# A change to a kernel

A Trainium2 kernel in Tile. Each change is traced through the code before it is run; then its result is given, and at the end why.

## The inputs

From the reference program:

~~~python
D_MODEL = 2048
BATCH = 1
SEQ = 256
DEPTH = 1
HEAD_DIM = 128
SB_HEADS = 6
SB_BLOCK = 128
DIL_GROUPS = ((128, 1), (512, 4), (2048, 16))
DIL_HEADS_PER_GROUP = 2
DIL_HEADS = DIL_HEADS_PER_GROUP * len(DIL_GROUPS)
GLA_HEADS = 4
GLA_DK = 128
GLA_DV = 256
GLA_GATE_RANK = 16
GLA_GATE_TAU = 16.0
GLA_CHUNK = 64
N_BRANCH = 3
D_FF = -(-8 * D_MODEL // (3 * 256)) * 256
N_MOD = 6
EPS = 1e-6
SB_W = SB_HEADS * HEAD_DIM
DIL_W = DIL_HEADS * HEAD_DIM
DIL_OUT_W = DIL_HEADS_PER_GROUP * HEAD_DIM
GLA_QK_W = GLA_HEADS * GLA_DK
GLA_V_W = GLA_HEADS * GLA_DV
IN_SPLITS = (SB_W, SB_W, SB_W, DIL_W, DIL_W, DIL_W, GLA_QK_W, GLA_QK_W, GLA_V_W, GLA_V_W, GLA_GATE_RANK, N_BRANCH * D_MODEL)
IN_WIDTH = sum(IN_SPLITS)
kernel_name = "hybrid_sb_dilated_gla_adaln_block"
_drawn_inputs = setup_inputs
def setup_inputs(seed: int = 0) -> dict:
    key = jax.random.key(seed)
    ks = jax.random.split(key, 20)
    L, D = DEPTH, D_MODEL
    def normal(k, shape, scale):
        return jax.random.normal(k, shape, jnp.float32) * scale
    return {
        "x": normal(ks[0], (BATCH, SEQ, D), 1.0),
        "c": normal(ks[1], (BATCH, D), 1.0),
        "w_ada": normal(ks[2], (L, D, N_MOD * D), 0.5 * D ** -0.5),
        "b_ada": normal(ks[3], (L, N_MOD * D), 0.02),
        "norm1_gain": 1.0 + normal(ks[4], (L, D), 0.02),
        "norm2_gain": 1.0 + normal(ks[5], (L, D), 0.02),
        "w_in": normal(ks[6], (L, D, IN_WIDTH), D ** -0.5),
        "sb_q_gain": 1.0 + normal(ks[7], (L, HEAD_DIM), 0.02),
        "sb_k_gain": 1.0 + normal(ks[8], (L, HEAD_DIM), 0.02),
        "dil_q_gain": 1.0 + normal(ks[9], (L, HEAD_DIM), 0.02),
        "dil_k_gain": 1.0 + normal(ks[10], (L, HEAD_DIM), 0.02),
        "w_gla_a": normal(ks[11], (L, GLA_GATE_RANK, GLA_QK_W), GLA_GATE_RANK ** -0.5),
        "b_gla_a": normal(ks[12], (L, GLA_QK_W), 0.02),
        "gla_out_gain": 1.0 + normal(ks[13], (L, GLA_DV), 0.02),
        "w_br_sb": normal(ks[14], (L, SB_W, D), SB_W ** -0.5),
        "w_br_dil": normal(ks[15], (L, DIL_OUT_W, D), DIL_OUT_W ** -0.5),
        "w_br_gla": normal(ks[16], (L, GLA_V_W, D), GLA_V_W ** -0.5),
        "w_out": normal(ks[17], (L, D, D), D ** -0.5),
        "w_ffn_in": normal(ks[18], (L, D, 2 * D_FF), D ** -0.5),
        "w_ffn_out": normal(ks[19], (L, D_FF, D), D_FF ** -0.5),
    }
def setup_inputs(seed=0):
    import zlib
    import numpy as np
    out = dict(_drawn_inputs(seed))
    spreads = {}
    factors = {'norm1_gain': 8.0,
     'norm2_gain': 8.0,
     'sb_q_gain': 28.673,
     'sb_k_gain': 30.827,
     'dil_q_gain': 8.0,
     'dil_k_gain': 8.0,
     'w_gla_a': 2.965,
     'b_gla_a': 41.957,
     'gla_out_gain': 8.0}
    for name, (base, spread) in spreads.items():
        noise = np.random.default_rng([zlib.crc32(name.encode()), seed]).standard_normal(out[name].shape)
        drawn = base * np.exp(spread * noise) if base else spread * noise
        out[name] = __import__('jax').numpy.asarray(drawn.astype(out[name].dtype))
    for name, factor in factors.items():
        out[name] = (out[name] * factor).astype(out[name].dtype)
    return out
~~~

## The kernel

This version passes the check below. Parts that the changes do not touch are left out, as marked.

~~~python
from contextlib import ExitStack, contextmanager, nullcontext
import numpy as np
import concourse.bass as bass
import concourse.tile as tile
from concourse import mybir
from concourse.masks import make_identity
from concourse._compat import with_exitstack
F32 = mybir.dt.float32
F32R = mybir.dt.float32r
U8 = mybir.dt.uint8
AF = mybir.ActivationFunctionType
ALU = mybir.AluOpType
AX = mybir.AxisListType
P = 128
T = 256
NT = T // P
D = 2048
KC = D // P
DFF = 5632
NB = 512
EPS = 1e-6
COL_A = 7680
COL_G = 7696
N_SB = 6
N_DIL = 6
N_GLA = 4
SEG_SHIFT1, SEG_SCALE1, SEG_GATE1, SEG_SHIFT2, SEG_SCALE2, SEG_GATE2 = range(6)
RATE_IN, RATE_MID, RATE_FFN = 0.8, 0.6, 0.65
RATE_OUT = 2.0
DEFER = 4
AHEAD = 4000
WARM = (22, 38, 13)
FIN = 13
GROUPS = ((0, 3), (3, 7), (7, 11), (11, 16))
GLA_LEVELS = (1, 2, 4, 8, 16, 32, 64)
NFF = 11
N2_AT = (10, 11)
FAST = range(1, 8)
PAIRS = ((0, 0), (1, 0), (6, 1), (2, 0), (7, 1), (3, 0), (4, 0), (5, 0))
RANK = 16
ROW_N1, ROW_N2, ROW_SBQ, ROW_SBK, ROW_DILQ, ROW_DILK, ROW_GB, ROW_GG = 16, 32, 48, 49, 50, 51, 52, 56
def shape_constants():
    i = np.arange(P)
    low = (i[:, None] > i[None, :]).astype(np.float32)
    bias = np.where(i[:, None] < i[None, :], 0.0, -1e30).astype(np.float32)
# ... lines 46 to 49 left out
    for window, dil in ((128, 1), (512, 4), (2048, 16)):
        ok = (delta >= 0) & (delta % dil == 0) & (delta <= window)
        dist.append(np.where(ok, delta, 1e30).astype(np.float32))
    dist = np.stack(dist, axis=1)
    masks = []
    for lv in GLA_LEVELS:
        seg = (i[:, None] // (2 * lv)) == (i[None, :] // (2 * lv))
        masks.append(seg & ((i[:, None] // lv) % 2 == 0) & ((i[None, :] // lv) % 2 == 1))
    masks.append(i[:, None] == i[None, :])
    masks = np.stack(masks, axis=1).astype(np.float32)
    return {"k_low": low, "k_bias": bias, "k_dist": dist, "k_lvl": masks}
@with_exitstack
def trunk(ctx: ExitStack, tc: tile.TileContext, I, out):
    nc = tc.nc
    const = ctx.enter_context(tc.tile_pool(name="const", bufs=1))
    slot = ctx.enter_context(tc.tile_pool(name="slot", bufs=1))
    wp = ctx.enter_context(tc.tile_pool(name="wp", bufs=4))
    sp = ctx.enter_context(tc.tile_pool(name="sp", bufs=3))
    psa = ctx.enter_context(tc.tile_pool(name="psa", bufs=4, space=bass.MemoryType.PSUM))
    psm = ctx.enter_context(tc.tile_pool(name="psm", bufs=4, space=bass.MemoryType.PSUM))
    uid = [0]
    def nm(base):
        uid[0] += 1
        return f"{base}_{uid[0]}"
    def S(tag, shape, dtype=F32):
        return slot.tile(shape, dtype, tag=tag, name=nm(tag))
    def small(shape, dtype=F32, bufs=8):
        return sp.tile(shape, dtype, tag="tiny", name=nm("tiny"), bufs=bufs)
    def scr(shape, dtype=F32):
        return sp.tile(shape, dtype, tag="scr", name=nm("scr"))
    def acc_bank(shape=None):
        return psa.tile(shape or [P, NB], F32, tag="acc", name=nm("acc"))
    def misc_bank(shape):
        return psm.tile(shape, F32, tag="misc", name=nm("misc"))
    @contextmanager
    def prio(offset=AHEAD):
        with tc.high_priority(offset=offset):
            start = tc.cur_priority
            yield
            n = tc.cur_priority - start
        tc.cur_priority += n
    state = {"rate": 0.0}
    bg = []
    after = []
    later = []
    def tick(n):
        state["due"] = state.get("due", 0.0) + n
        while state["due"] >= 1.0:
            state["due"] -= 1.0
            for work in (bg, after):
                if work and next(work[0], "end") == "end":
                    work.pop(0)
    def flush():
        while bg or after:
            tick(1)
    def load_weights(src, k0, k1, c0, w=NB, spare=(), ahead=True):
        parts = []
        step = (2 * NB) // w
        with prio() if ahead else nullcontext():
            for ka in range(k0, k1, step):
                n = min(step, k1 - ka)
                raw = wp.tile([P, step, w], F32, tag="raw", name=nm("raw"))
                nc.sync.dma_start(
                    raw[:, :n, :],
                    src[ka * P : (ka + n) * P, c0 : c0 + w].rearrange("(k p) c -> p k c", p=P),
                )
                i = len(spare) - (k1 - ka)
                if i >= 0:
                    hi = S(spare[i], [P, step, w], F32R)
                    lo = S(spare[i + 1], [P, step, w], F32R)
                else:
                    hi = wp.tile([P, step, w], F32R, tag="whi", name=nm("whi"), bufs=4)
                    lo = wp.tile([P, step, w], F32R, tag="wlo", name=nm("wlo"), bufs=4)
                with tc.issue_after(state["casts_after"]) if "casts_after" in state else nullcontext():
                    state["cast"] = nc.scalar.copy(hi[:, :n, :], raw[:, :n, :])
                state["split"] = nc.vector.tensor_tensor(lo[:, :n, :], raw[:, :n, :], hi[:, :n, :].bitcast(F32), op=ALU.subtract)
                parts += [(hi[:, i, :], lo[:, i, :]) for i in range(n)]
        return parts
    def mm3(ps, lh, ll, rh, rl, start, stop, seeded=False):
        nc.tensor.matmul(ps, lh, rh, start=start, stop=False, skip_group_check=seeded)
        nc.tensor.matmul(ps, lh, rl, start=False, stop=False, skip_group_check=seeded)
        state["mm"] = nc.tensor.matmul(ps, ll, rh, start=False, stop=stop, skip_group_check=seeded)
    def block(pss, act, src, k0, k1, c0, base=0, w=None, tiles=range(NT), go_on=False, more=False, seeded=False,
              steps=None):
        if w is None:
            w = load_weights(src, k0, k1, c0)
        for k in range(k0, k1):
            if (k - k0) % 2 == 0 and tiles[-1] == NT - 1:
                tick(state["rate"])
            if k - k0 == DEFER and later:
                with tc.issue_after(state["mm"].ins), prio():
                    later.pop()()
            if steps and k - k0 in steps:
                with tc.issue_after(state["mm"].ins), prio():
                    steps[k - k0]()
            wh, wl = w[k - k0]
            for t in tiles:
                h, l = act(base + k, t)
                mm3(pss[t], h, l, wh, wl, k == k0 and not go_on, k == k1 - 1 and not more, seeded)
    def split_from_psum(hi, lo, ps):
        nc.scalar.copy(hi, ps)
        nc.vector.tensor_tensor(lo, ps, hi.bitcast(F32), op=ALU.subtract)
    ident = const.tile([P, P], F32, name="ident")
    make_identity(nc, ident)
    made = next(i for i in reversed(nc.cur_bb.bb.instructions) if i.engine == mybir.EngineType.Pool)
    eps_c = const.tile([P, 3], F32, name="eps_c")
    nc.vector.memset(eps_c[:, 2:3], 1.0)
    ones_r = const.tile([P, P], F32R, name="ones_r")
# ... lines 158 to 162 left out
    first = prio(40000)
    first.__enter__()
    def by_chunk(name):
        return I[name].rearrange("o (k p) -> (o k) p", p=P)
# ... lines 167 to 170 left out
    csil = const.tile([P, KC], F32, name="csil")
# ... lines 172 to 179 left out
    vec = const.tile([P, 58], F32, name="vec")
    bada = const.tile([P, 96], F32, name="bada")
# ... lines 182 to 196 left out
    def turn_vectors():
        cols_ps = misc_bank([P, 64])
        nc.tensor.transpose(cols_ps[:, :58], rows[:58, :], ident[:58, :58])
        nc.scalar.copy(vec, cols_ps[:, :58])
        bada_ps = misc_bank([P, 96])
        state["row_turn"] = nc.tensor.transpose(bada_ps, brow[:96, :], ident[:96, :96])
        nc.scalar.copy(bada, bada_ps)
    def rsqrt_parts(ss, inv_n, shape):
        v = small(shape)
        nc.vector.tensor_scalar(v, ss, inv_n, EPS, op0=ALU.mult, op1=ALU.add)
        y = small(shape)
        nc.scalar.activation(y, v, AF.Ln)
        nc.scalar.activation(y, y, AF.Exp, scale=-0.5)
        z = small(shape)
        nc.vector.scalar_tensor_tensor(z, y, y, v, op0=ALU.mult, op1=ALU.mult)
        nc.vector.tensor_scalar(z, z, -0.5, 1.5, op0=ALU.mult, op1=ALU.add)
        return y, z
    def rsqrt(ss, inv_n, shape):
        v = small(shape)
        nc.vector.tensor_scalar(v, ss, inv_n, EPS, op0=ALU.mult, op1=ALU.add)
        y = small(shape)
        nc.scalar.activation(y, v, AF.Ln)
        nc.scalar.activation(y, y, AF.Exp, scale=-0.5)
        z = small(shape)
        nc.vector.tensor_mul(z, y, y)
        nc.vector.tensor_mul(z, z, v)
        nc.vector.tensor_scalar(z, z, -0.5, 1.5, op0=ALU.mult, op1=ALU.add)
        nc.vector.tensor_mul(y, y, z)
        return y
    w_ada = I["w_ada"]
    def ada_mac(acc, raw, k):
        c = csil[:, k : k + 1]
        if k == 0:
            nc.vector.tensor_scalar(acc, raw, c, None, op0=ALU.mult)
        else:
            nc.vector.scalar_tensor_tensor(acc, raw, c, acc, op0=ALU.mult, op1=ALU.add)
    ADA_TAGS = ("T4", "T5", "OS0", "OS1", "OS2", "OD")
    mod1 = const.tile([P, 2, KC], F32, name="mod1")
# ... lines 235 to 267 left out
    def column_sum(ps, acc):
        return nc.tensor.matmul(ps, acc, ones[:, 0:1], start=True, stop=True)
    def turned_sums(dst, acc, behind=None):
        n = dst.shape[1]
        ps = misc_bank([P, n, P])
        for i in range(n):
            with tc.issue_after(behind) if behind is not None else nullcontext():
                nc.tensor.transpose(ps[:, i, :], acc[:, i * P : (i + 1) * P], ident)
        nc.vector.reduce_sum(dst, ps, axis=AX.X)
    def finish_columns(ps, dst, seg, k0, gain_row=None):
        n = dst.shape[1]
        o = seg * KC + k0
        nc.vector.tensor_tensor(dst, ps, bada[:, o : o + n], op=ALU.add)
        if gain_row is not None:
            g = vec[:, gain_row + k0 : gain_row + k0 + n]
            state["finish"] = nc.vector.scalar_tensor_tensor(dst, dst, 1.0, g, op0=ALU.add, op1=ALU.mult)
    ring = {"tags": ("AR0", "AR1"), "n": 0}
    def araw(shape, dtype=F32):
        ring["n"] += 1
        return S(ring["tags"][ring["n"] % len(ring["tags"])], shape, dtype)
    macs = []
    def mac():
        acc, j, k, raw, done = macs.pop(0)
        with tc.issue_after(state["split"].ins):
            ada_mac(acc[j], raw, k)
        if done is not None:
            after.append(done)
    def ada_segment_steps(acc, seg, done):
        for k in range(KC):
            for j in range(2):
                while len(macs) >= len(ring["tags"]):
                    mac()
                raw = araw([P, 2 * NB])
                c0 = seg * D + j * 2 * NB
                with prio():
                    nc.sync.dma_start(raw, w_ada[k * P : (k + 1) * P, c0 : c0 + 2 * NB])
                macs.append((acc, j, k, raw, done if (k, j) == (KC - 1, 1) else None))
                yield
    def last_macs():
        while macs:
            mac()
            yield
    xT = [S(f"T{j}", [P, 4, T]) for j in range(4)]
    xin = [S(f"A{9 + j}", [P, 2, NB]) for j in range(4)]
    def load_x():
        for t in range(NT):
            for hf in range(2):
                nc.sync.dma_start(
                    xin[2 * t + hf].rearrange("p a b -> p (a b)"),
                    I["x"][t * P : (t + 1) * P, hf * 2 * NB : (hf + 1) * 2 * NB],
                )
# ... lines 319 to 347 left out
    def keep_warm(n):
        ps = acc_bank()
        for _ in range(n):
            state["warm"] = nc.tensor.matmul(ps, ones_r, wide, start=True, stop=True)
    wide = S("H2", [P, NB], F32R)
    nc.vector.tensor_copy(wide, ones[:, 0:1].to_broadcast([P, NB]))
    hT = ([S(f"H{j}", [P, 4, T], F32R) for j in range(4)], [S(f"H{4 + j}", [P, 4, T], F32R) for j in range(4)])
    def make_h(k, sh, sc, early=False):
        src = xT[k // 4][:, k % 4, :]
        hf = scr([P, T])
        hi = hT[0][k // 4][:, k % 4, :]
        done = nc.scalar.activation(hi, src, AF.Identity, bias=sh, scale=sc)
        state.setdefault("h_first", done)
        state["h_hi"] = done
        if early:
            nc.vector.tensor_scalar(hf, src, sc, sh, op0=ALU.mult, op1=ALU.add)
        else:
            nc.scalar.activation(hf, src, AF.Identity, bias=sh, scale=sc)
        state["h_lo"] = nc.vector.tensor_tensor(hT[1][k // 4][:, k % 4, :], hf, hi.bitcast(F32), op=ALU.subtract)
    def h_at(k, t):
        c = slice(t * P, (t + 1) * P)
        return hT[0][k // 4][:, k % 4, c], hT[1][k // 4][:, k % 4, c]
    w_in = I["w_in"]
    A = [None] * 13
# ... lines 372 to 374 left out
    LAST = len(GROUPS) - 1
    def proj_block(g, b, w=None, carry=False, steps=None):
        k0, k1 = GROUPS[g]
        go_on = bool(carried)
        pss = carried.pop() if go_on else [acc_bank() for _ in range(NT)]
        seeded = g == LAST and not go_on
# ... lines 381 to 399 left out
    def h_group(g):
        k0, k1 = GROUPS[g]
        sh, sc = gains[g]
        for k in range(k0, k1):
            make_h(k, sh[:, k - k0 : k - k0 + 1], sc[:, k - k0 : k - k0 + 1], g == 0)
    early = []
    def first_group():
# ... lines 407 to 409 left out
        raws = []
        def load(ks):
            for k in ks:
                raw = S(tags[k % len(tags)], [P, 2, w])
                nc.sync.dma_start(raw, w_ada[k * P : (k + 1) * P, : 2 * D].rearrange("p (s c) -> p s c", s=2)[:, :, :w])
                raws.append(raw)
# ... lines 416 to 435 left out
        def last_mac(q):
            return ada_mac(acc[:, :, chunk(q)], raws[KC - 1][:, :, chunk(q)], KC - 1)
# ... lines 438 to 467 left out
    qg_sb = const.tile([P, 2], F32, name="qgains")
# ... lines 469 to 482 left out
        for _ in nxt:
# ... lines 484 to 500 left out
    def head(c, t):
        return A[c // 4][:, t, (c % 4) * P : (c % 4 + 1) * P]
    def head2(c):
        return A[c // 4][:, :, (c % 4) * P : (c % 4 + 1) * P]
    def heads(b):
        return A[b].rearrange("p t (h d) -> p t h d", d=P)
# ... lines 507 to 510 left out
        for b, h0, h1, _ in parts:
# ... lines 512 to 520 left out
        for (b, h0, h1, _), c in zip(parts, places):
# ... lines 522 to 526 left out
    def qk_turn(parts, behind=None):
        for b, h0, h1, gain in parts:
            for h in range(h0, h1, 2):
                ps = misc_bank([P, NT, 2, P])
                for t in range(NT):
                    for i in range(2):
                        with tc.issue_after(behind) if behind is not None else nullcontext():
                            nc.tensor.transpose(ps[:, t, i, :], heads(b)[:, t, h + i, :], ident)
                nc.scalar.activation(heads(b)[:, :, h : h + 2, :], ps, AF.Copy, scale=gain(h))
# ... lines 536 to 540 left out
    def stick_breaking():
        os_ = [S(f"OS{j}", [P, 2, 2, T], F32R) for j in range(3)]
        hi = [o[:, 0] for o in os_]
        lo = [o[:, 1] for o in os_]
        both = bias.unsqueeze(1).to_broadcast([P, 2, P])
        live = {}
        def scores(h):
# ... lines 548 to 563 left out
            live[h] = soft, neg, parts
        def sums(h):
            lb, w, parts = live[h]
            cum = misc_bank([P, W3])
            for i in range(2):
                nc.tensor.matmul(cum, low_r, parts[:, i, :], start=i == 0, stop=False)
                nc.tensor.matmul(cum[:, P:T], ones_r, parts[:, i, T:W3], start=False, stop=i == 1)
            nc.vector.tensor_tensor(lb, lb, cum, op=ALU.subtract)
            nc.scalar.activation(w, lb, AF.Exp)
        def output(h):
            w, cv = live[h][1], 2 * N_SB + h
            o = misc_bank([P, T])
            nc.tensor.matmul(o, head(cv, 0), w[:, 0:T], start=True, stop=False)
            nc.tensor.matmul(o[:, P:T], head(cv, 1), w[:, T:W3], start=False, stop=True)
            split_from_psum(hi[h // 2][:, h % 2, :], lo[h // 2][:, h % 2, :], o)
        def step(i):
            for work, h in ((output, i - 3), (sums, i - 2), (scores, i)):
                if 0 <= h < N_SB:
                    work(h)
        return hi, lo, step
    def gla():
        hl = S("T6", [P, KC, 2, RANK], F32R)
        for k in range(0, KC, 8):
            raw = wp.tile([P, 8, P], F32, tag="raw", name=nm("raw"))
# ... lines 588 to 592 left out
        ps = misc_bank([P, T])
# ... lines 594 to 641 left out
        sc_cross = S("T6", [P, N_GLA, P])
        def at(x, h, t):
            return x[:, h * T + t * P : h * T + (t + 1) * P]
        def scatter_diagonal():
            for t in range(NT):
                ps = misc_bank([P, N_GLA, P])
                for h in range(N_GLA):
                    nc.tensor.matmul(ps[:, h, :], at(kT, h, t), at(qT, h, t), start=True, stop=True)
                nc.vector.copy_predicated(
                    sc_same[:, t * N_GLA : (t + 1) * N_GLA, :],
                    lvl[:, len(GLA_LEVELS), :].unsqueeze(1).to_broadcast([P, N_GLA, P]), ps
                )
# ... lines 654 to 692 left out
        def vh(h, t):
            return A[11 + h // 2][:, t, (h % 2) * T : (h % 2 + 1) * T]
# ... lines 695 to 715 left out
    def dilated():
        prob = [S(f"T{j}", [P, 2, W3]) for j in range(3)]
        mx = const.tile([P, NT, N_DIL], F32, name="dmax")
        sm = const.tile([P, NT, N_DIL], F32, name="dsum")
# ... lines 720 to 737 left out
        def weights():
# ... lines 739 to 741 left out
            G = lambda x, g: x[:, :, 2 * g : 2 * g + 2]
# ... lines 743 to 753 left out
    def mixture_rows(prob, sm, lse, den, spans):
        G = lambda x, g: x[:, :, 2 * g : 2 * g + 2]
        coef = const.tile([P, NT, N_DIL], F32, name="dcoef")
        for g in range(3):
            nc.vector.tensor_mul(G(coef, g), G(sm, g), den)
        nc.vector.reciprocal(coef, coef)
        nc.vector.tensor_mul(coef, coef, lse)
        for h in range(N_DIL):
            p = prob[h // 2][:, h % 2, :]
            for t, (a, b) in enumerate(spans):
                nc.vector.tensor_scalar(p[:, a:b], p[:, a:b], coef[:, t, h : h + 1], None, op0=ALU.mult)
    def mixture(prob):
        oT = S("OD", [P, 2, 2, T], F32R)
        def turn(j):
            out = []
            for g in range(3):
                pt = misc_bank([P, W3])
                for i in range(3):
                    nc.tensor.transpose(pt[:, i * P : (i + 1) * P], prob[g][:, j, i * P : (i + 1) * P], ident)
                pT = scr([P, W3])
                nc.scalar.copy(pT, pt)
                out.append(pT)
            return out
        def products(j, pTs):
            o = misc_bank([P, T])
            for g, pT in enumerate(pTs):
                cv = 30 + 2 * g + j
                nc.tensor.matmul(o, head(cv, 0), pT[:, 0:T], start=g == 0, stop=False)
                nc.tensor.matmul(o[:, P:T], head(cv, 1), pT[:, T:W3], start=False, stop=g == 2)
            split_from_psum(oT[:, 0, j, :], oT[:, 1, j, :], o)
        turned = []
        def first():
            turned.append(turn(0))
        def second():
            products(0, turned[0])
            turned.append(turn(1))
        return oT, {4: first, 7: second, 10: lambda: products(1, turned[1])}
    mod2 = {}
    def columns(seg, acc):
        for _ in range(4):
            yield
        v = const.tile([P, KC], F32, name=nm("mod2"))
        for i in range(0, KC, 4):
            turned_sums(v[:, i : i + 4], acc[:, i * P : (i + 4) * P], state["mm"].ins)
            yield
        finish_columns(v, v, seg, 0, ROW_N2 if seg == SEG_SCALE2 else None)
        mod2[seg] = v
    def rows_of(name, seg, acc):
        quarters = [a[:, c : c + NB] for a in acc for c in (0, NB)]
        for j, q in enumerate(quarters):
            br = scr([1, NB])
            nc.sync.dma_start(br, I["b_ada"][:, seg * D + j * NB : seg * D + (j + 1) * NB])
            nc.vector.tensor_add(q[0:1, :], q[0:1, :], br)
            yield
        for _ in range(4):
            yield
        for q in quarters:
            ps = misc_bank([P, NB])
            for c in (slice(0, T), slice(T, NB)):
                hl = S("T6", [P, 2, T], F32R)
                hi, lo = hl[:, 0, :], hl[:, 1, :]
                nc.scalar.copy(hi, q[:, c])
                nc.vector.tensor_tensor(lo, q[:, c], hi.bitcast(F32), op=ALU.subtract)
                yield
                yield
                with tc.issue_after(state["mm"].ins):
                    nc.tensor.matmul(ps[:, c], ones_r, hi, start=True, stop=False)
                    nc.tensor.matmul(ps[:, c], ones_r, lo, start=False, stop=True)
            nc.scalar.copy(q, ps)
            yield
        state[name] = quarters
    def halves(acc):
        return [acc[:, : 2 * NB], acc[:, 2 * NB :]]
    def background():
        for seg in (SEG_SHIFT2, SEG_GATE1, SEG_SCALE2):
            if seg == SEG_GATE1:
                acc = [S(f"T{4 + j}", [P, 2 * NB]) for j in range(2)]
                yield from ada_segment_steps(acc, seg, rows_of("gate1", seg, acc))
            else:
                acc = S("ada", [P, D])
                yield from ada_segment_steps(halves(acc), seg, columns(seg, acc))
        yield from last_macs()
# ... lines 836 to 860 left out
        pss = [acc_bank() for _ in range(NT)]
# ... lines 862 to 869 left out
    def gate_block(n, br, steps=None):
        pss = [acc_bank() for _ in range(NT)]
        c0 = COL_G + br * D + n * NB
        block(pss, h_at, w_in, 0, KC, c0, steps=steps)
        g = S(gtags[n % 2][br], [P, NT, NB])
        with prio():
            for t in range(NT):
                if n == 0:
                    nc.scalar.copy(g[:, t, :], pss[t])
                else:
                    nc.scalar.activation(g[:, t, :], pss[t], AF.Sigmoid)
        gates[n, br] = g
# ... lines 882 to 901 left out
        hi = S(gtag[0][j], [P, 4, T], F32R)
        lo = S(gtag[1][j], [P, 4, T], F32R)
# ... lines 904 to 918 left out
    def sb_at(k, t):
        c = slice(t * P, (t + 1) * P)
        return sb_hi[k // 2][:, k % 2, c], sb_lo[k // 2][:, k % 2, c]
    def dil_at(k, t):
        c = slice(t * P, (t + 1) * P)
        return od[:, 0, k, c], od[:, 1, k, c]
    def gla_at(k, t):
        c = slice(t * P, (t + 1) * P)
        return ogT[0][k // 4][:, k % 4, c], ogT[1][k // 4][:, k % 4, c]
    ytags = (("A9", "A10"), ("A0", "A1"), ("T1", "T2"), ("A5", "A6"))
    yT = []
    def transpose_split(src, hi, lo, t, bank=misc_bank):
        ps = bank([P, 4, P])
        for i in range(4):
            nc.tensor.transpose(ps[:, i, :], src[:, i * P : (i + 1) * P], ident)
        c = slice(t * P, (t + 1) * P)
        split_from_psum(hi[:, :, c], lo[:, :, c], ps)
    def y_block(n):
        y = S("T3", [P, NT, NB])
        for br, (src, kc, act) in enumerate(
            ((I["w_br_sb"], 6, sb_at), (I["w_br_dil"], 2, dil_at), (I["w_br_gla"], 8, gla_at))
        ):
            pss = [misc_bank([P, NB]) if br == 1 else acc_bank() for _ in range(NT)]
            block(pss, act, src, 0, kc, n * NB)
            with prio():
                for t in range(NT):
                    g = gates[n, br][:, t, :]
# ... lines 946 to 950 left out
        hi = S(ytags[n][0], [P, 4, T], F32R)
        lo = S(ytags[n][1], [P, 4, T], F32R)
        def turn():
            for t in range(NT):
                transpose_split(y[:, t, :], hi, lo, t)
        later.append(turn)
        yT.append((hi, lo))
    for br in range(3):
        gate_block(1, br)
# ... lines 960 to 968 left out
    def y_at(k, t):
        c = slice(t * P, (t + 1) * P)
        return yT[k // 4][0][:, k % 4, c], yT[k // 4][1][:, k % 4, c]
    while "gate1" not in state:
        tick(1)
    gate1 = state["gate1"]
    x2 = []
    x2ss = const.tile([P, NT, 4], F32, name="x2ss")
    def residual(n, t, ps):
        xr = x2[n][:, t, :]
        tmp = scr([P, NB])
        nc.vector.tensor_mul(tmp, gate1[n], ps)
        nc.vector.tensor_add(xr, xr, tmp)
        junk = scr([P, NB])
        nc.scalar.activation(junk, xr, AF.Square, accum_out=x2ss[:, t, n : n + 1])
    def norm2_rows(t):
        ss = small([P, 1])
        nc.vector.reduce_sum(ss, x2ss[:, t, :], axis=AX.X)
        r, r2 = rsqrt_parts(ss, 1.0 / D, [P, 1])
        xs = S("ada", [P, D])
        for j in range(KC // 4):
            nc.vector.tensor_scalar(
                xs[:, j * NB : (j + 1) * NB], x2[j][:, t, :], r, r2, op0=ALU.mult, op1=ALU.mult
            )
        return xs
    def norm2_turn(t, xs):
        c = slice(t * P, (t + 1) * P)
        banks = []
        for j in range(KC // 4):
            ps = misc_bank([P, 4, P])
            for i in range(4):
                k = 4 * j + i
                nc.tensor.transpose(ps[:, i, :], xs[:, k * P : (k + 1) * P], ident)
            banks.append(ps)
        for j, ps in enumerate(banks):
            hf = S(f"T6", [P, 4, P]) if (j, t) == (3, 0) else scr([P, 4, P])
            if j == 3:
                h2_raw.append(hf)
            for i in range(4):
                k = 4 * j + i
                nc.scalar.activation(
                    hf[:, i, :], ps[:, i, :], AF.Identity, bias=sh2[:, k : k + 1], scale=sc2[:, k : k + 1]
                )
            hi = h2[0][j][:, :, c]
            nc.scalar.copy(hi, hf)
            nc.vector.tensor_tensor(h2[1][j][:, :, c], hf, hi.bitcast(F32), op=ALU.subtract)
    h2_raw = []
    for n in range(4):
        xr = S(("A2", "A3", "A4", "A8")[n], [P, NT, NB])
        nc.sync.dma_start(xr, I["x"][:, n * NB : (n + 1) * NB].rearrange("(t p) c -> p t c", p=P))
        x2.append(xr)
    for n in range(3):
        pss = [acc_bank() for _ in range(NT)]
        block(pss, y_at, I["w_out"], 0, KC, n * NB)
        with prio():
            for t in range(NT):
                residual(n, t, pss[t])
    w = load_weights(I["w_out"], 0, KC, 3 * NB, spare=("T0", "T3", "OS0", "OS1", "OS2", "OD", "A7", "A11"))
    flush()
    sh2, sc2 = mod2[SEG_SHIFT2], mod2[SEG_SCALE2]
    h2 = ([S(f"H{j}", [P, 4, T], F32R) for j in range(4)], [S(f"H{4 + j}", [P, 4, T], F32R) for j in range(4)])
    for t in range(NT):
        ps = acc_bank()
        block({t: ps}, y_at, None, 0, KC, 0, w=w, tiles=(t,), steps={N2_AT[0]: lambda: norm2_turn(0, xs)} if t else None)
        with prio():
            residual(3, t, ps)
            xs = norm2_rows(t)
    def h2_at(k, t):
        c = slice(t * P, (t + 1) * P)
        return h2[0][k // 4][:, k % 4, c], h2[1][k // 4][:, k % 4, c]
    ftags = ["A0", "A1", "A5", "A6", "A7", "A9", "A10", "A11", "A12", "T0", "T1", "T2", "T3", "T4", "T5",
             "OS0", "OS1", "OS2", "OD", "KD", "H0", "H1"]
    w_ff = I["w_ffn_in"]
    def gate2_bg():
        acc = halves(S("ada", [P, D]))
        yield from ada_segment_steps(acc, SEG_GATE2, rows_of("gate2", SEG_GATE2, acc))
        yield from last_macs()
    def sums_of_h2():
        sf = S("KC", [P, 4, 2, P])
        (a0, b0), (a1, b1) = ((h[:, 0:4:2, :], h[:, 1:4:2, :]) for h in h2_raw)
        for dst, x, y, op in (
            (0, a1, b1, ALU.add), (2, a0, a1, ALU.subtract), (1, sf[:, 0], a0, ALU.subtract), (3, b0, sf[:, 1], ALU.subtract)
        ):
            nc.vector.tensor_tensor(sf[:, dst], x, y, op=op)
        hi, lo = S("OS1", [P, 4, 2, P], F32R), S("OS2", [P, 4, 2, P], F32R)
        nc.scalar.copy(hi, sf)
        nc.vector.tensor_tensor(lo, sf, hi.bitcast(F32), op=ALU.subtract)
        return hi, lo
    def load_pair(p, c0, c1, fast):
        def raw_at(c):
            raw = wp.tile([P, 2, NB], F32, tag="raw", name=nm("raw"))
            nc.sync.dma_start(raw, w_ff[2 * p * P : (2 * p + 2) * P, c : c + NB].rearrange("(k p) c -> p k c", p=P))
            return raw
        def split(src):
            n = src.shape[1]
            hi = wp.tile([P, 2, NB], F32R, tag="whi", name=nm("whi"), bufs=4)
            lo = wp.tile([P, 2, NB], F32R, tag="wlo", name=nm("wlo"), bufs=4)
            nc.scalar.copy(hi[:, :n, :], src)
            state["split"] = nc.vector.tensor_tensor(lo[:, :n, :], src, hi[:, :n, :].bitcast(F32), op=ALU.subtract)
            return [(hi[:, i, :], lo[:, i, :]) for i in range(n)]
        sub = lambda dst, x, y: nc.vector.tensor_tensor(dst, x, y, op=ALU.subtract)
        with prio():
            if not fast:
                return [split(raw_at(c0)), split(raw_at(c1))]
            r0, r1 = raw_at(c0), raw_at(c1)
            b11, b21 = split(r0)
            ta, tb = S("OD", [P, 2, NB]), S("KD", [P, 2, NB])
            sub(ta[:, 0], r1[:, 0], r0[:, 0])
            sub(ta[:, 1], r1[:, 1], r1[:, 0])
            (b22,) = split(r1[:, 1:2])
            sub(tb[:, 0], r1[:, 1], ta[:, 0])
            sub(tb[:, 1], r0[:, 1], tb[:, 0])
            t1, t3 = split(ta)
            t2, t4 = split(tb)
            return b11, b21, b22, t1, t3, t2, t4
    def fast_unit(i):
        own, other = (misc_bank, acc_bank) if i % 2 else (acc_bank, misc_bank)
        ws = [load_pair(p, i * NB, DFF + i * NB, fast) for p, fast in PAIRS]
        o = [[own([P, NB]) for _ in range(NT)] for _ in range(2)]
        shared = []
        last_fast = max(n for n, (_, fast) in enumerate(PAIRS) if fast)
        add = lambda dst, x, y: nc.vector.tensor_tensor(dst, x, y, op=ALU.add)
        for n, ((p, fast), w) in enumerate(zip(PAIRS, ws)):
            tick(2 * state["rate"])
            if n == 1 and later:
                with tc.issue_after(state["mm"].ins), prio():
                    later.pop()()
            if n == last_fast + 2:
                with prio():
                    add(o[0][0], o[0][0], first)
                    add(o[1][0], o[1][0], u[:, 1])
            if n == last_fast + 3:
                with prio():
                    add(o[0][1], o[0][1], third)
                    add(o[1][1], o[1][1], u[:, 0])
            begun, merged = n > 0, n > last_fast
            if fast:
                if not shared:
                    shared = [other([P, NB]) for _ in range(4)]
                    p1, p5, p7, p6 = shared
                    begun = False
                else:
                    begun = True
                s = [(h2s[0][:, j, p - 6, :], h2s[1][:, j, p - 6, :]) for j in range(4)]
                a, b = 2 * p, 2 * p + 1
                lefts = (h2_at(a, 0), h2_at(b, 0), s[3], s[0], s[2], s[1], h2_at(b, 1))
                for dst, (h, l), (wh, wl) in zip((p1, o[0][0], o[1][0], p5, p7, p6, o[0][1]), lefts, w):
                    mine = dst in shared
                    mm3(dst, h, l, wh, wl, mine and not begun, n == last_fast, False)
            else:
                for c in range(2):
                    for t in range(NT):
                        for k in range(2):
                            h, l = h2_at(2 * p + k, t)
                            mm3(o[c][t], h, l, *w[c][k], not begun and k == 0,
                                k == 1 and (n == len(PAIRS) - 1 or n > last_fast or (c, t) == (1, 1) and n == last_fast - 1), n > last_fast)
            if n == last_fast:
                with prio():
                    u, first, third = S("KC", [P, 2, NB]), S("T6", [P, NB]), scr([P, NB])
                    nc.scalar.copy(first, p1)
                    add(u[:, 0], p6, first)
                    add(u[:, 1], p5, u[:, 0])
                    add(third, p7, u[:, 0])
                    add(u[:, 0], p5, third)
        return o
    state["rate"] = RATE_FFN
    ring["tags"] = ("AR0", "AR1", "KC")
    act = []
    for i in range(NFF):
        if i in FAST:
            pg, pu = fast_unit(i)
        else:
            pg = [acc_bank() for _ in range(NT)]
        if i == FAST[-1] + 1:
            bg.append(gate2_bg())
        if i in FAST:
            pass
        elif i == 0:
            w = load_weights(w_ff, 0, KC, 0, spare=("A12", "KD", "A9", "A10", "A0", "A1", "T1", "T2"))
            for t in range(NT):
                block(pg, h2_at, None, 0, KC, 0, w=w, tiles=(t,), steps=None if t else {N2_AT[1]: lambda: norm2_turn(1, xs)})
        else:
            block(pg, h2_at, w_ff, 0, KC, i * NB)
        sgs = []
        with prio():
            for t in range(NT):
                sg = scr([P, NB])
                nc.scalar.activation(sg, pg[t], AF.Sigmoid)
                nc.vector.tensor_mul(sg, sg, pg[t])
                sgs.append(sg)
        if i == 0:
            h2s = sums_of_h2()
        if i not in FAST:
            pu = [acc_bank() for _ in range(NT)]
            block(pu, h2_at, w_ff, 0, KC, DFF + i * NB)
        hi = S(ftags[2 * i], [P, 4, T], F32R)
        lo = S(ftags[2 * i + 1], [P, 4, T], F32R)
        with prio():
            for t in range(NT):
                nc.vector.tensor_mul(sgs[t], sgs[t], pu[t])
        def turn(sgs=sgs, hi=hi, lo=lo, bank=acc_bank if i + 1 in FAST and i % 2 == 0 else misc_bank):
            for t in range(NT):
                transpose_split(sgs[t], hi, lo, t, bank)
        later.append(turn)
        act.append((hi, lo))
    def act_at(k, t):
        c = slice(t * P, (t + 1) * P)
        return act[k // 4][0][:, k % 4, c], act[k // 4][1][:, k % 4, c]
    LASTK, LASTC = 4, NB // 2
    def add_out(n, t, ps, a=0, end=NB, base=0, store=True):
        tmp = scr([P, end - a])
        nc.vector.tensor_mul(tmp, gate2[n][:, a:end], ps[:, a - base : end - base])
        xr = x2[n][:, t, a:end]
        nc.vector.tensor_add(xr, xr, tmp)
        if store:
            nc.sync.dma_start(out[t * P : (t + 1) * P, n * NB + a : n * NB + end], xr)
    KF = 4 * NFF
    CUT = KF - 14
    w_fo = I["w_ffn_out"]
    for n in range(4):
        pss = [acc_bank() for _ in range(NT)]
        if n == 3:
            block(pss, act_at, w_fo, 0, CUT, n * NB, more=True)
            w = load_weights(w_fo, CUT, KF, n * NB, spare=[f"H{j}" for j in range(2, 8)])
            block(pss, act_at, None, CUT, KF, 0, w=w, tiles=(0,), go_on=True)
            with prio():
                add_out(n, 0, pss[0])
            block(pss, act_at, None, CUT, KF - LASTK, 0, w=w, tiles=(1,), go_on=True, more=True)
            side = acc_bank()
            for cols, ps in ((slice(0, NB - LASTC), pss[1][:, : NB - LASTC]), (slice(NB - LASTC, NB), side[:, :LASTC])):
                for k in range(KF - LASTK, KF):
                    wh, wl = w[k - CUT]
                    h, l = act_at(k, 1)
                    mm3(ps, h, l, wh[:, cols], wl[:, cols], k == KF - LASTK and cols.start > 0, k == KF - 1)
                if cols.start == 0:
                    add_out(n, 1, pss[1], end=NB - LASTC)
                    add_out(n, 1, pss[1], NB - LASTC, store=False)
            add_out(n, 1, side, NB - LASTC, base=NB - LASTC)
        else:
            if n == 0:
                state["rate"] = RATE_OUT
            block(pss, act_at, w_fo, 0, KF, n * NB)
            if n == 0:
                flush()
                gate2 = state["gate2"]
            with prio():
                for t in range(NT):
                    add_out(n, t, pss[t])
_INS = ["x", "c", "w_ada", "b_ada", "norm1_gain", "norm2_gain", "w_in", "sb_q_gain", "sb_k_gain", "dil_q_gain",
        "dil_k_gain", "w_gla_a", "b_gla_a", "gla_out_gain", "w_br_sb", "w_br_dil", "w_br_gla", "w_out", "w_ffn_in",
        "w_ffn_out"]
def kernel(**inputs):
    import concourse.bacc as _bacc
    from concourse.bass_utils import run_bass_kernel_spmd as _run
    nc = _bacc.Bacc("TRN2", target_bir_lowering=False, num_devices=1)
    arrays, aps = {}, {}
    for name in _INS:
# ... lines 1226 to 1230 left out
    for name, a in arrays.items():
        aps[name] = nc.dram_tensor(name, a.shape, mybir.dt.from_np(a.dtype), kind="ExternalInput").ap()
    out = nc.dram_tensor("out", (T, D), F32, kind="ExternalOutput").ap()
# ... lines 1234 to 1238 left out
~~~

## The check

Each version is built for the chip and then run in the instruction-level simulator with its race detector on. The run must end, and the outputs must be finite and agree with the reference within bounds. A version can fail by a data race, a semaphore race, a deadlock, NaN or inf, wrong values, a read of memory that it has not written, or a refusal by the build. The simulator fills memory that was never written with NaN and refuses most reads of bytes that still belong to an earlier tile. Tile gives a tile its slot at its first write; tiles of one tag take their slots in the order in which the code first writes them, while other ready work may be reordered; a deadlock over slots is found when the kernel is built. The race detector takes semaphore waits and drains, with what follows from them, as order. Queue order serves between TensorE's matmuls and transposes, except in the row-tile case below; on another engine it does not order a compute instruction's write after an earlier compute instruction's read, whatever the distance. It also counts as data races, when nothing orders them, two engines on one PSUM bank and 32-partition quadrant, reads included; two matmuls from different row tiles of one tiling mode into one bank and quadrant; and two Pool instructions in which different Q7 cores both read or both write the same 16 partitions, the cores being counted from each operand's start partition. A wait on an engine's compute instruction covers its earlier compute instructions. Most reads of SBUF or PSUM bytes last written under another tensor's name are refused, padding included.

## Change 1, to the kernel above

~~~diff
--- before.py
+++ after.py
@@ -26,7 +26,8 @@
 N_GLA = 4
 SEG_SHIFT1, SEG_SCALE1, SEG_GATE1, SEG_SHIFT2, SEG_SCALE2, SEG_GATE2 = range(6)
 RATE_IN, RATE_MID, RATE_FFN = 0.8, 0.6, 0.65
-RATE_OUT = 2.0
+RATE_OUT = 2.5
+LOOK = 3
 DEFER = 4
 AHEAD = 4000
 WARM = (22, 38, 13)
@@ -36,6 +37,10 @@
 NFF = 11
 N2_AT = (10, 11)
 FAST = range(1, 8)
+OUT_UNITS = (4, 5, 6)
+OUT_A = tuple((p, 0) for p in range(7)) + tuple(x for i in range(6) for x in ((8 + i, 1), ((7, 14, 15, 16, 17, 18)[i], 0))) + (
+    (19, 0), (20, 0), (21, 0))
+OUT_B = ((0, 0), (1, 0)) + tuple(x for i in range(6) for x in ((8 + i, 1), (2 + i, 0)))
 PAIRS = ((0, 0), (1, 0), (6, 1), (2, 0), (7, 1), (3, 0), (4, 0), (5, 0))
 RANK = 16
 ROW_N1, ROW_N2, ROW_SBQ, ROW_SBK, ROW_DILQ, ROW_DILK, ROW_GB, ROW_GG = 16, 32, 48, 49, 50, 51, 52, 56
@@ -1002,8 +1007,7 @@
             banks.append(ps)
         for j, ps in enumerate(banks):
             hf = S(f"T6", [P, 4, P]) if (j, t) == (3, 0) else scr([P, 4, P])
-            if j == 3:
-                h2_raw.append(hf)
+            h2_raw[j, t] = hf
             for i in range(4):
                 k = 4 * j + i
                 nc.scalar.activation(
@@ -1012,7 +1016,7 @@
             hi = h2[0][j][:, :, c]
             nc.scalar.copy(hi, hf)
             nc.vector.tensor_tensor(h2[1][j][:, :, c], hf, hi.bitcast(F32), op=ALU.subtract)
-    h2_raw = []
+    h2_raw = {}
     for n in range(4):
         xr = S(("A2", "A3", "A4", "A8")[n], [P, NT, NB])
         nc.sync.dma_start(xr, I["x"][:, n * NB : (n + 1) * NB].rearrange("(t p) c -> p t c", p=P))
@@ -1043,21 +1047,26 @@
         acc = halves(S("ada", [P, D]))
         yield from ada_segment_steps(acc, SEG_GATE2, rows_of("gate2", SEG_GATE2, acc))
         yield from last_macs()
-    def sums_of_h2():
-        sf = S("KC", [P, 4, 2, P])
-        (a0, b0), (a1, b1) = ((h[:, 0:4:2, :], h[:, 1:4:2, :]) for h in h2_raw)
+    def sums_of(sf, h, a, b):
+        (a0, b0), (a1, b1) = ((x[:, a, :], x[:, b, :]) for x in h)
         for dst, x, y, op in (
             (0, a1, b1, ALU.add), (2, a0, a1, ALU.subtract), (1, sf[:, 0], a0, ALU.subtract), (3, b0, sf[:, 1], ALU.subtract)
         ):
             nc.vector.tensor_tensor(sf[:, dst], x, y, op=op)
+    def sums_of_h2():
+        out = {}
+        sf = S("KC", [P, 4, 2, P])
+        sums_of(sf, [h2_raw[3, t] for t in range(NT)], slice(0, 4, 2), slice(1, 4, 2))
         hi, lo = S("OS1", [P, 4, 2, P], F32R), S("OS2", [P, 4, 2, P], F32R)
         nc.scalar.copy(hi, sf)
         nc.vector.tensor_tensor(lo, sf, hi.bitcast(F32), op=ALU.subtract)
-        return hi, lo
-    def load_pair(p, c0, c1, fast):
+        for n in range(2):
+            out[6 + n] = [(hi[:, j, n, :], lo[:, j, n, :]) for j in range(4)]
+        return out
+    def load_pair(src, p, c0, c1, fast, tags):
         def raw_at(c):
             raw = wp.tile([P, 2, NB], F32, tag="raw", name=nm("raw"))
-            nc.sync.dma_start(raw, w_ff[2 * p * P : (2 * p + 2) * P, c : c + NB].rearrange("(k p) c -> p k c", p=P))
+            nc.sync.dma_start(raw, src[2 * p * P : (2 * p + 2) * P, c : c + NB].rearrange("(k p) c -> p k c", p=P))
             return raw
         def split(src):
             n = src.shape[1]
@@ -1072,7 +1081,7 @@
                 return [split(raw_at(c0)), split(raw_at(c1))]
             r0, r1 = raw_at(c0), raw_at(c1)
             b11, b21 = split(r0)
-            ta, tb = S("OD", [P, 2, NB]), S("KD", [P, 2, NB])
+            ta, tb = (S(tag, [P, 2, NB]) for tag in tags)
             sub(ta[:, 0], r1[:, 0], r0[:, 0])
             sub(ta[:, 1], r1[:, 1], r1[:, 0])
             (b22,) = split(r1[:, 1:2])
@@ -1081,56 +1090,66 @@
             t1, t3 = split(ta)
             t2, t4 = split(tb)
             return b11, b21, b22, t1, t3, t2, t4
-    def fast_unit(i):
-        own, other = (misc_bank, acc_bank) if i % 2 else (acc_bank, misc_bank)
-        ws = [load_pair(p, i * NB, DFF + i * NB, fast) for p, fast in PAIRS]
+    def fast_products(src, c0, c1, order, at, sums, own, other, tags, hooks={}, more=False):
+        ws = []
+        def load(n):
+            while len(ws) < min(n, len(order)):
+                ws.append(load_pair(src, order[len(ws)][0], c0, c1, order[len(ws)][1], tags))
+        load(LOOK if hooks else len(order))
         o = [[own([P, NB]) for _ in range(NT)] for _ in range(2)]
         shared = []
-        last_fast = max(n for n, (_, fast) in enumerate(PAIRS) if fast)
-        add = lambda dst, x, y: nc.vector.tensor_tensor(dst, x, y, op=ALU.add)
-        for n, ((p, fast), w) in enumerate(zip(PAIRS, ws)):
+        end = len(order)
+        first_fast, last_fast = (f(n for n, (_, fast) in enumerate(order) if fast) for f in (min, max))
+        last_plain = max(n for n in range(last_fast) if not order[n][1])
+        add = lambda dst, x: nc.vector.tensor_tensor(dst, dst, x, op=ALU.add)
+        def merge(half):
+            with prio():
+                add(o[0][half], (first, third)[half])
+                add(o[1][half], u[:, 1 - half])
+        for n, (p, fast) in enumerate(order):
             tick(2 * state["rate"])
+            if n in hooks:
+                hooks[n]()
+            load(n + LOOK)
+            w = ws[n]
             if n == 1 and later:
                 with tc.issue_after(state["mm"].ins), prio():
                     later.pop()()
-            if n == last_fast + 2:
-                with prio():
-                    add(o[0][0], o[0][0], first)
-                    add(o[1][0], o[1][0], u[:, 1])
-            if n == last_fast + 3:
-                with prio():
-                    add(o[0][1], o[0][1], third)
-                    add(o[1][1], o[1][1], u[:, 0])
-            begun, merged = n > 0, n > last_fast
+            for half in range(2):
+                if n == last_fast + 2 + half:
+                    merge(half)
+            merged = n > last_fast
             if fast:
                 if not shared:
                     shared = [other([P, NB]) for _ in range(4)]
                     p1, p5, p7, p6 = shared
-                    begun = False
-                else:
-                    begun = True
-                s = [(h2s[0][:, j, p - 6, :], h2s[1][:, j, p - 6, :]) for j in range(4)]
+                s = sums[p]
                 a, b = 2 * p, 2 * p + 1
-                lefts = (h2_at(a, 0), h2_at(b, 0), s[3], s[0], s[2], s[1], h2_at(b, 1))
+                lefts = (at(a, 0), at(b, 0), s[3], s[0], s[2], s[1], at(b, 1))
                 for dst, (h, l), (wh, wl) in zip((p1, o[0][0], o[1][0], p5, p7, p6, o[0][1]), lefts, w):
-                    mine = dst in shared
-                    mm3(dst, h, l, wh, wl, mine and not begun, n == last_fast, False)
+                    mm3(dst, h, l, wh, wl, n == first_fast and any(dst is x for x in shared), n == last_fast)
             else:
                 for c in range(2):
                     for t in range(NT):
                         for k in range(2):
-                            h, l = h2_at(2 * p + k, t)
-                            mm3(o[c][t], h, l, *w[c][k], not begun and k == 0,
-                                k == 1 and (n == len(PAIRS) - 1 or n > last_fast or (c, t) == (1, 1) and n == last_fast - 1), n > last_fast)
+                            h, l = at(2 * p + k, t)
+                            closed = n == end - 1 and not more or merged or (c, t) == (1, 1) and n == last_plain
+                            mm3(o[c][t], h, l, *w[c][k], n == 0 and k == 0, k == 1 and closed, merged)
             if n == last_fast:
                 with prio():
                     u, first, third = S("KC", [P, 2, NB]), S("T6", [P, NB]), scr([P, NB])
                     nc.scalar.copy(first, p1)
-                    add(u[:, 0], p6, first)
-                    add(u[:, 1], p5, u[:, 0])
-                    add(third, p7, u[:, 0])
-                    add(u[:, 0], p5, third)
+                    nc.vector.tensor_tensor(u[:, 0], p6, first, op=ALU.add)
+                    nc.vector.tensor_tensor(u[:, 1], p5, u[:, 0], op=ALU.add)
+                    nc.vector.tensor_tensor(third, p7, u[:, 0], op=ALU.add)
+                    nc.vector.tensor_tensor(u[:, 0], p5, third, op=ALU.add)
+        for half in range(2):
+            if end <= last_fast + 2 + half:
+                merge(half)
         return o
+    def fast_unit(i):
+        own, other = (misc_bank, acc_bank) if i % 2 else (acc_bank, misc_bank)
+        return fast_products(w_ff, i * NB, DFF + i * NB, PAIRS, h2_at, h2s, own, other, ("OD", "KD"))
     state["rate"] = RATE_FFN
     ring["tags"] = ("AR0", "AR1", "KC")
     act = []
@@ -1185,35 +1204,50 @@
     KF = 4 * NFF
     CUT = KF - 14
     w_fo = I["w_ffn_out"]
-    for n in range(4):
-        pss = [acc_bank() for _ in range(NT)]
-        if n == 3:
-            block(pss, act_at, w_fo, 0, CUT, n * NB, more=True)
-            w = load_weights(w_fo, CUT, KF, n * NB, spare=[f"H{j}" for j in range(2, 8)])
-            block(pss, act_at, None, CUT, KF, 0, w=w, tiles=(0,), go_on=True)
-            with prio():
-                add_out(n, 0, pss[0])
-            block(pss, act_at, None, CUT, KF - LASTK, 0, w=w, tiles=(1,), go_on=True, more=True)
-            side = acc_bank()
-            for cols, ps in ((slice(0, NB - LASTC), pss[1][:, : NB - LASTC]), (slice(NB - LASTC, NB), side[:, :LASTC])):
-                for k in range(KF - LASTK, KF):
-                    wh, wl = w[k - CUT]
-                    h, l = act_at(k, 1)
-                    mm3(ps, h, l, wh[:, cols], wl[:, cols], k == KF - LASTK and cols.start > 0, k == KF - 1)
-                if cols.start == 0:
-                    add_out(n, 1, pss[1], end=NB - LASTC)
-                    add_out(n, 1, pss[1], NB - LASTC, store=False)
-            add_out(n, 1, side, NB - LASTC, base=NB - LASTC)
-        else:
-            if n == 0:
-                state["rate"] = RATE_OUT
-            block(pss, act_at, w_fo, 0, KF, n * NB)
-            if n == 0:
-                flush()
-                gate2 = state["gate2"]
-            with prio():
-                for t in range(NT):
-                    add_out(n, t, pss[t])
+    out_sums = {}
+    def sums_of_unit(n):
+        e = OUT_UNITS[n]
+        full = S("AR0", [P, 4, T])
+        nc.vector.tensor_tensor(full, act[e][0].bitcast(F32), act[e][1].bitcast(F32), op=ALU.add)
+        sf = S("AR1", [P, 4, 2, P])
+        sums_of(sf, [full[:, :, t * P : (t + 1) * P] for t in range(NT)], slice(0, 4, 2), slice(1, 4, 2))
+        hi, lo = (S(f"H{2 + 2 * n + i}", [P, 4, 2, P], F32R) for i in range(2))
+        nc.scalar.copy(hi, sf)
+        nc.vector.tensor_tensor(lo, sf, hi.bitcast(F32), op=ALU.subtract)
+        for m in range(2):
+            out_sums[2 * e + m] = [(hi[:, j, m, :], lo[:, j, m, :]) for j in range(4)]
+    state["rate"] = RATE_OUT
+    hooks = {at: (lambda n=n: sums_of_unit(n)) for n, at in enumerate((1, 2, 4))}
+    hooks[7] = flush
+    o = fast_products(w_fo, 0, NB, OUT_A, act_at, out_sums, acc_bank, misc_bank, ("AR0", "AR1"), hooks)
+    gate2 = state["gate2"]
+    with prio():
+        for n in range(2):
+            for t in range(NT):
+                add_out(n, t, o[n][t])
+    o = fast_products(w_fo, 2 * NB, 3 * NB, OUT_B, act_at, out_sums, misc_bank, acc_bank, ("AR0", "AR1"), more=True)
+    REST = 2 * len(OUT_B)
+    block(o[0], act_at, w_fo, REST, KF, 2 * NB, go_on=True, seeded=True)
+    with prio():
+        for t in range(NT):
+            add_out(2, t, o[0][t])
+    n, pss = 3, o[1]
+    block(pss, act_at, w_fo, REST, CUT, n * NB, go_on=True, more=True, seeded=True)
+    w = load_weights(w_fo, CUT, KF, n * NB, spare=[f"H{j}" for j in range(2, 8)])
+    block(pss, act_at, None, CUT, KF, 0, w=w, tiles=(0,), go_on=True, seeded=True)
+    with prio():
+        add_out(n, 0, pss[0])
+    block(pss, act_at, None, CUT, KF - LASTK, 0, w=w, tiles=(1,), go_on=True, more=True, seeded=True)
+    side = acc_bank()
+    for cols, ps in ((slice(0, NB - LASTC), pss[1][:, : NB - LASTC]), (slice(NB - LASTC, NB), side[:, :LASTC])):
+        for k in range(KF - LASTK, KF):
+            wh, wl = w[k - CUT]
+            h, l = act_at(k, 1)
+            mm3(ps, h, l, wh[:, cols], wl[:, cols], k == KF - LASTK and cols.start > 0, k == KF - 1, cols.start == 0)
+        if cols.start == 0:
+            add_out(n, 1, pss[1], end=NB - LASTC)
+            add_out(n, 1, pss[1], NB - LASTC, store=False)
+    add_out(n, 1, side, NB - LASTC, base=NB - LASTC)
 _INS = ["x", "c", "w_ada", "b_ada", "norm1_gain", "norm2_gain", "w_in", "sb_q_gain", "sb_k_gain", "dil_q_gain",
         "dil_k_gain", "w_gla_a", "b_gla_a", "gla_out_gain", "w_br_sb", "w_br_dil", "w_br_gla", "w_out", "w_ffn_in",
         "w_ffn_out"]
~~~

### Trace

1. Hunks in order.
- Constants: `RATE_OUT` 2.0 to 2.5, plus `LOOK`, `OUT_UNITS`, `OUT_A` and `OUT_B`.
- `norm2_turn`: `h2_raw` becomes a dict keyed `[j, t]`.
- `sums_of` is split out of `sums_of_h2`, which now returns per-pair lists (tags KC, OS1, OS2).
- `load_pair` takes `src` and `tags`.
- `fast_unit` becomes `fast_products` with `order`, `hooks`, `more`, lazy loading and `merge`.
- Output: columns 0 and 1 by `OUT_A`, columns 2 and 3 by `OUT_B` followed by plain `block`s. New users of AR0, AR1, H2..H7, T6, KC and all eight PSUM banks.

2. Does the refactor keep the FFN units equal? `PAIRS` has fast indices 2 and 4, so first_fast=2, last_fast=4, last_plain=3 (the old `last_fast - 1`). The start flag for shared banks is `n == first_fast and any(dst is x ...)`, true exactly on the first fast pair. Merges fall at n=6 and 7 as before, and the tail loop tests `8 <= 6`, `8 <= 7`: nothing extra. `s = sums[p]` gives `hi[:, j, n, :]` with n = p-6, the old index. With empty hooks, everything is loaded ahead. The FFN path is unchanged.

3. `h2_raw[3, t]`: the tiles are the same as those appended before (T6 for t=0, scr for t=1), and `sums_of_h2()` runs after both turns, at i=0. Entries for j<3 are held only as Python objects, with no new access. Closed.

4. Do the pair lists cover the contraction? `OUT_A`: indices 0..6 are p 0..6; 7..18 alternate fast 8..13 with plain 7,14..18; 19..21 are p 19..21. That is 22 pairs, 44 k, each once. `OUT_B`: p 0,1, then fast 8..13 alternating with 2..7: 14 pairs, k 0..27. `REST = 28`, and the blocks then cover 28..43 and 28..29, 30..43 (CUT=30). Complete.

5. Operands of the fast pairs. `OUT_UNITS` 4,5,6 give keys 8..13. Pair 2e+m uses k=4e+2m and the next one; `slice(0, 4, 2)` puts k%4=0,2 at m=0,1 and `slice(1, 4, 2)` puts 1,3. `full` is hi+lo, [P,4,256], cut per row tile. The four combinations and the left order match the passing FFN use. Values agree with Winograd's scheme.

6. Suspicion: AR0/AR1 are also the ring of `gate2_bg`; could `full` or `ta` wait for a raw whose mac is held behind a split that needs `ta`? Count ticks. gate2_bg starts before unit 8's blocks: 6 blocks x 8 ticks x 0.65 = 31.2, so 31 or 32 steps. The generator needs 32 loading steps, 3 in `last_macs`, then its end, 36 in all. At n=0 of `OUT_A`, `tick(2 * state["rate"])` adds 5: 36 or 37. The last mac is emitted at step 35, before hook 1. So no later mac exists behind a new AR tile; AR order is raws, full/sf at n=1, 2, 4, then `ta`,`tb`. Index 7 is loaded at n=5 by `load(n + LOOK)`, after hook 4. No cycle.

7. `hooks[7] = flush`: rows_of starts at step 35 and takes 28 yields plus its end, near step 63. Ticks reach about 61 at n=5 and 66 at n=6, so it is finished or is flushed at n=7, before the four shared `misc_bank` tiles are created. `gate2 = state["gate2"]` exists. Its T6 halves also precede `first = S("T6")`.

8. Could the scr slots (three) jam? Unit 10's two `sgs` live until its turn, popped at n=1; the bias rows `br` take the third one at a time, or wait for transposes that need only n=0's matmuls. `third` comes at n=17 with all of these released. No cycle forms.

9. H tags: the out sums write H2/H3, H4/H5, H6/H7 at n=1,2,4. Former tenants `h2` have their last readers in unit 10's matmuls. Act 10 sits in H0,H1, separate, written by the turn at n=1, first read at p=20. Later `spare` H2..H7 is written after `OUT_B`, whose matmuls are the last readers. All shapes are 4096 bytes per partition, as before. AR0/AR1 tiles [4,256], [4,2,128], [2,512] are also 4096 bytes.

10. PSUM slots. `OUT_A`: o takes four acc banks (unit 10's pg, pu are read out), shared takes four misc banks at n=7 after rows_of and the turn. `OUT_B`: o in misc once p1,p5,p7,p6 are drained at n=17 of `OUT_A`; shared in acc at n=2, after add_out, which is emitted earlier, drains o. `side` takes an acc bank when the shared ones are drained. Demand never exceeds four of either.

11. Accumulate flags, `OUT_A`: n=0,k=0 starts each o bank; fast adds without start; shared start at n=7. Stops: o[1][1] at n=16 (last_plain), the others at n=17. Merged pairs 18..21 use skip checks and start=False. Merge at n=19 and 20 writes by VectorE; the Trainium skill's PSUM page says such writes leave the has_written bits, which earlier matmuls set, so later matmuls add onto the merged data. Right values.

12. `OUT_B`: last_fast=12, last_plain=11, end=14. The loop never reaches n=14, so the tail tests `14 <= 14` and `14 <= 15` run both merges once. The following `block` has go_on and seeded, so start is False and it adds. In the final tail, pss[1]'s left half passes seeded True with no start, while `side` starts at k=40. The right half of pss[1] holds k<40 and is added with store=False, then side is added and stored. Each k is counted once.

13. Bank conflicts: merge on VectorE against matmuls in the same bank is within one tile, which Tile serialises. VectorE PSUM inputs: `add(dst, x)` has one from PSUM, x in SBUF; `p6, first` likewise. This satisfies the PSUM page's one-PSUM-input rule.

14. Weight slots: a fast pair fills all four whi and wlo slots, as in the FFN units. Loads in `OUT_B` go all ahead, in code order; matmuls consume them in the same order. `ta`,`tb` are released by their own splits. No slot waits on something written after it in a loop.

15. Python names: `first`, `third`, `u` are cells of `fast_products`, set at last_fast before either merge; the hook lambdas bind `n=n`; the comprehension's `at` stays local. Rounding from extra sums is of the kind used in seven FFN units.

16. Weighing: no fault followed. The riskiest access is AR0/AR1 shared by background raws, sums and weight differences; the 36-step count closed by the n=0 tick, ahead of hook 1, closes it. Left-out lines (gla, y_block and others) are untouched. The forecast is a pass.

Verdict before the run: it passes the check (chance of passing: 83 in 100).

### Result

The version passed the check. It also gave the right result on a Trainium2 chip.

## Why change 1 passed

A near version deadlocked:

~~~text
DeadlockException: Deadlock detected!
Tile KC_2615_11902 (needed by I-11903, InstDMACopy from kernel.py::307) is waiting for a slot of tag 'KC' of pool 'slot' (bufs=1); all of that tag's slots are held by KC_2438_11489.
Tile scr_2619_11940 (needed by I-11941, InstDMACopy from kernel.py::809) is waiting for a slot of tag 'scr' of pool 'sp' (bufs=3); all of that tag's slots are held by scr_2616_11907, scr_2617_11910, scr_2618_11937.
Tile AR0_2489_11641 (needed by I-11643, InstTensorTensor from kernel.py::1077) is waiting for a slot of tag 'AR0' of pool 'slot' (bufs=1); all of that tag's slots are held by AR0_2439_11516.
[cut]
~~~

From that version to this one:

~~~diff
--- before.py
+++ after.py
@@ -28,4 +28,5 @@
 RATE_IN, RATE_MID, RATE_FFN = 0.8, 0.6, 0.65
 RATE_OUT = 2.5
+LOOK = 3
 DEFER = 4
 AHEAD = 4000
@@ -1091,5 +1092,9 @@
             return b11, b21, b22, t1, t3, t2, t4
     def fast_products(src, c0, c1, order, at, sums, own, other, tags, hooks={}, more=False):
-        ws = [load_pair(src, p, c0, c1, fast, tags) for p, fast in order]
+        ws = []
+        def load(n):
+            while len(ws) < min(n, len(order)):
+                ws.append(load_pair(src, order[len(ws)][0], c0, c1, order[len(ws)][1], tags))
+        load(LOOK if hooks else len(order))
         o = [[own([P, NB]) for _ in range(NT)] for _ in range(2)]
         shared = []
@@ -1102,8 +1107,10 @@
                 add(o[0][half], (first, third)[half])
                 add(o[1][half], u[:, 1 - half])
-        for n, ((p, fast), w) in enumerate(zip(order, ws)):
+        for n, (p, fast) in enumerate(order):
             tick(2 * state["rate"])
             if n in hooks:
                 hooks[n]()
+            load(n + LOOK)
+            w = ws[n]
             if n == 1 and later:
                 with tc.issue_after(state["mm"].ins), prio():
@@ -1211,5 +1218,5 @@
             out_sums[2 * e + m] = [(hi[:, j, m, :], lo[:, j, m, :]) for j in range(4)]
     state["rate"] = RATE_OUT
-    hooks = {1 + 2 * n: (lambda n=n: sums_of_unit(n)) for n in range(len(OUT_UNITS))}
+    hooks = {at: (lambda n=n: sums_of_unit(n)) for n, at in enumerate((1, 2, 4))}
     hooks[7] = flush
     o = fast_products(w_fo, 0, NB, OUT_A, act_at, out_sums, acc_bank, misc_bank, ("AR0", "AR1"), hooks)
~~~

The risk is the tag pair AR0/AR1 with one slot each: it serves the ring of `gate2_bg` (`ring["tags"]` includes both), the output's `full` and `sf` sums, and its `ta, tb`. A ring slot frees only after its mac, and `mac()` runs under `tc.issue_after(state["split"].ins)`.

In the near version the list `ws = [load_pair(...) for p, fast in order]` wrote every load before `tick`. The last ring macs were then written afterwards, at n=0, behind the final split of all 22 pairs. That split comes after `ta`, which needs AR0, held by a ring tile whose mac was queued behind it. The message fits: AR0_2489 waits on AR0_2439 for an InstTensorTensor at line 1077, which counts out as the `sub` lambda of that version, so it is the first `sub` into `ta`; KC_2615 is the last ring raw, scr_2619 the fourth `br`, both stuck behind it. The message lists waits; the `issue_after` edge is read from the code.

Now `load(LOOK if hooks else len(order))` writes only three plain pairs first. `tick` at n=0 emits all remaining macs; `load(n + LOOK)` reaches index 7, the first fast pair, at n=5. The deciding rule, from the check's statement of Tile: tiles of one tag are first written in code order, so the final split's `wlo` tile cannot come before the ones split from `ta`. FFN fast units used OD/KD, outside the ring. `OUT_B` may load all ahead because every ring mac and every tile of `sums_of_unit` is written before its loads.

The trace in hindsight. The forecast was right, and step 6 decided it. Its count recomputes: 6 x 8 x 0.65 = 31.2 ticks, 36 generator steps with the last mac at step 35, and 5 more ticks at n=0. The near version's message agrees with 31 steps before that: one ring raw (KC_2615) and then `br` tiles. Index 7 loaded at n=5 also holds. The result settles the doubts on slots, accumulate flags and merged values for the simulator, and the chip run gave the right result. No step rested on left-out lines. Step 6 asked about the very cycle that caught the near version, though it did not say that loading everything ahead would close it.

To carry over. When weight loads borrow slots from a background ring whose releases wait behind the latest split (`issue_after(state["split"].ins)`), check that the ring's last release is written in the code before the first load that borrows its tag.
